# A change to a kernel

A Trainium2 kernel in raw Bass. Each change is traced through the code before it is run; then its result is given, and at the end why.

## The inputs

From the reference program:

~~~python
D_MODEL = 2048
BATCH = 1
SEQ = 256
DEPTH = 1
HEAD_DIM = 128
GRID_W = 64
Q_BLOCK = 128
EPS = 1e-6
A_HEADS = D_MODEL // (2 * HEAD_DIM)
A_KV_HEADS = A_HEADS // 4
A_GROUP = A_HEADS // A_KV_HEADS
A_ROPE_THETA = 10000.0
AXIAL_DIM = HEAD_DIM // 2
B_VDIM = 2 * HEAD_DIM
B_HEADS = D_MODEL // (2 * B_VDIM)
PARTIAL_ROPE_DIM = HEAD_DIM // 4
PARTIAL_ROPE_THETA = 500000.0
A_Q = A_HEADS * HEAD_DIM
A_KV = A_KV_HEADS * HEAD_DIM
B_QK = B_HEADS * 2 * HEAD_DIM
B_V = B_HEADS * B_VDIM
D_IN = A_Q + 2 * A_KV + 2 * B_QK + B_V
D_MIX = A_Q + B_V
D_FF = 5632
DEPTH_2 = 2
CTX_LEN = 256
POOL_WIDTH = D_MODEL // 4
CONV_WIDTH = D_MODEL // 4
NA_WIDTH = D_MODEL - POOL_WIDTH - CONV_WIDTH
MIX_WIDTH = POOL_WIDTH + NA_WIDTH + CONV_WIDTH
POOL_WINDOWS = (2, 4, 8, 16)
POOL_GROUP = POOL_WIDTH // len(POOL_WINDOWS)
NA_HEAD_DIM = 64
NA_HEADS = NA_WIDTH // NA_HEAD_DIM
NA_KH = 8
NA_KW = 16
ROPE_THETA = 10000.0
CONV_K = 31
NORM_EPS = 1e-6
LN_EPS = 1e-5
OFF_A_V = 0
def setup_inputs(seed=0):
    out = dict(first_inputs(seed))
    for name, value in second_inputs(seed + 1).items():
        if name != "x":
            out[name + "_2"] = value
    return out
def setup_inputs(seed=0):
    import zlib
    import numpy as np
    out = dict(_drawn_inputs(seed))
    spreads = {}
    factors = {'ffn1_norm': 5.081,
     'mix_norm': 3.025,
     'a_q_norm': 8.0,
     'a_k_norm': 8.0,
     'b_q_norm': 4.934,
     'b_k_norm': 4.578,
     'b_subln': 5.887,
     'ffn2_norm': 8.0,
     'out_norm': 2.875,
     'ctx_2': 2.794,
     'b_mod_2': 8.0,
     'norm_g_2': 8.0,
     'pool_scale_2': 4.243,
     'na_rpb_2': 24.703,
     'conv_dw_b_2': 57.762,
     'conv_ln_g_2': 42.021,
     'conv_ln_b_2': 64.0,
     'conv_pw_b_2': 60.247,
     'final_norm_g_2': 21.201}
    for name, (base, spread) in spreads.items():
        noise = np.random.default_rng([zlib.crc32(name.encode()), seed]).standard_normal(out[name].shape)
        drawn = base * np.exp(spread * noise) if base else spread * noise
        out[name] = __import__('jax').numpy.asarray(drawn.astype(out[name].dtype))
    for name, factor in factors.items():
        out[name] = (out[name] * factor).astype(out[name].dtype)
    return out
~~~

## The kernel

This version passes the check below. Parts that the changes do not touch are left out, as marked.

~~~python
from contextlib import ExitStack
import numpy as np
import concourse.bass as bass
from concourse import mybir
F32 = mybir.dt.float32
F32R = mybir.dt.float32r
ACT = mybir.ActivationFunctionType
ALU = mybir.AluOpType
AX = mybir.AxisListType.X
P = 128
D = 2048
KT = D // P
L = 256
CH = 512
# ... lines 15 to 18 left out
HD = 128
# ... lines 20 to 22 left out
NA_H, NA_D = 16, 64
GRID = 64
RPB_R, RPB_C = 15, 31
# ... lines 26 to 34 left out
def rope_tables():
    t = np.arange(L, dtype=np.float32)
    rows, cols = np.floor(t / GRID).astype(np.float32), (t % GRID).astype(np.float32)
# ... lines 38 to 41 left out
    def pair(dim):
        r, c = table(rows, dim, 10000.0), table(cols, dim, 10000.0)
        return [np.concatenate([r[k], c[k]], 1) for k in range(2)]
    a = pair(64)
    b = table(t, 32, 500000.0)
    n = [np.tile(m, (1, 2)) for m in pair(32)]
# ... lines 48 to 56 left out
def bias_rows(rpb):
    q, k = np.arange(GRID)[:, None], np.arange(GRID)[None, :]
    first = np.clip(q - 8, 0, GRID - 16)
    cols = np.clip(k - q + RPB_C // 2, 0, RPB_C - 1)
    rows = np.arange(6)[None, :] + 5 - np.arange(2)[:, None]
    b = rpb[:, :, rows[:, None, :, None], cols[None, :, None, :]]
# ... lines 63 to 67 left out
def build(nc, a, out, xs_dram):
    ctx = ExitStack()
    with ctx:
        sem_names = """raw0 raw1 raw2 raw3 hi_made lo_made pieces_used acc_done acc_taken tp_done tg_full tg_hi
            tg_lo ss_made var_made sd_made const_in rows_in cols_made cols_taken gate_act dve_step
# ... lines 73 to 79 stand in the diff
        base = (nc.sbuf_base + 63) // 64 * 64
        top = [base]
        def at(name, offset, shape, dt=F32):
            top[0] = max(top[0], base + offset + 4 * int(np.prod(shape[1:])))
            return nc.alloc_sbuf_tensor_at(name, shape, dt, offset=base + offset)
        K1 = 1024
# ... lines 86 to 88 left out
        H = 32 * K1
        Q = 96 * K1
        h1 = [at("h1_hi", H, [P, KT, L], F32R), at("h1_lo", H + 16 * K1, [P, KT, L], F32R)]
        x1 = at("x1", H + 48 * K1, [P, 2, D])
        zst = at("zst", H, [P, KT, 2 * L])
# ... lines 94 to 97 left out
        oT_hi = at("oT_hi", H + 32 * K1, [P, KT, L], F32R)
        oT_lo = [at(f"oT_lo{k}", Q + (20 + 8 * k) * K1, [P, KT // 2, L], F32R) for k in range(2)]
        cb = [at("cb0", Q + 96 * K1, [P, 2, KH]), at("cb1", H + 40 * K1, [P, 2, KH])]
        mw = at("mw", H + 32 * K1, [P, 2, KH])
# ... lines 102 to 118 left out
        hT = [at("hT_hi", H, [P, KT, 2 * L], F32R), at("hT_lo", H + 32 * K1, [P, KT, 2 * L], F32R)]
# ... lines 120 to 124 left out
        qkvg = at("qkvg", Q, [P, 4, 4, 2 * CH])
# ... lines 126 to 131 left out
        fgain = at("fgain", Q + 64 * K1, [P, D])
        yT = at("yT", Q + 64 * K1, [P, 4, 2, YW])
        cv = at("cv", Q + 73 * K1, [P, 4, 2 * L])
        ya = at("ya", Q + 83 * K1, [P, 4, CH])
# ... lines 136 to 142 stand in the diff
        rn = at("rn", H + 18 * K1, [P, 2, 2, P])
        zb = at("zb", H + 31 * K1, [P, 2, CH])
        sT = at("sT", H + 35 * K1, [P, 2, CH])
        cpw = at("cpw", H + 23 * K1, [P, 4, CH])
        cpb = at("cpb", H + 21 * K1, [P, CH])
        ball = at("ball", H + 39 * K1, [P, NA_H * 6 * GRID + L])
        bias = ball[:, 0:NA_H * 6 * GRID].rearrange("p (h n) -> p h n", n=6 * GRID)
        nil = ball[:, NA_H * 6 * GRID:]
# ... lines 151 to 188 left out
        acc = [ctx.enter_context(nc.psum_tensor(f"acc{i}", [P, CH], F32)) for i in range(4)]
        tp = [ctx.enter_context(nc.psum_tensor(f"tp{i}", [P, CH], F32)) for i in range(2)]
        cgw = ctx.enter_context(nc.psum_tensor("cgw", [P, 2, CH], F32))
        cg = [cgw[:, i, :] for i in range(2)]
# ... lines 193 to 216 left out
        for ly in range(2):
# ... lines 218 to 257 left out
        def wait(eng, name, value):
            if not isinstance(value, int) or value > 0:
                eng.wait_ge(S[name], value)
# ... lines 261 to 282 left out
        def hi_piece(act, g):
# ... lines 284 to 286 left out
            wait(act, "pieces_used", g + 1 - RING)
            act.activation(hi[:, g % RING, :], raw_piece(g), ACT.Copy).then_inc(S["hi_made"], 1)
# ... lines 289 to 298 left out
        def chunk_pieces(pe, src, nt, p0, kts, bank, free, after=None, before=None):
# ... lines 300 to 319 left out
        def bank_done(eng, ph, nt, c, t, kts=16):
# ... lines 321 to 338 left out
        def pair_cols(lap, u, off, width):
            first = lap * P + (u * P + off)
            return slice(first, first + width)
# ... lines 342 to 367 left out
        def _(sp):
            def unit(g, src):
                wait(sp, "lo_made", 4 * ((g - RING) // 2) + g % 2 + 3 if g >= RING else 0)
                sp.dma_start(raw[:, g % RING, :].rearrange("p (j n) -> p j n", j=2), src).then_inc(S[f"raw{g % RING}"], 16)
            def mod_load(n):
                wait(sp, "mod_done", n - 1)
                ly, m = divmod(n, MODS)
                cols = slice(m // 2 * P, (m // 2 + 1) * P)
# ... lines 376 to 414 left out
            for ly in range(2):
# ... lines 416 to 418 left out
                wait(sp, "acc_taken", phases[f"ca{ly}"].taken)
# ... lines 420 to 429 left out
                sp.dma_start(cpw[:], a["conv_pw_2"][ly].rearrange("(k p) n -> p k n", p=P)).then_inc(S["cf_in"], 16)
                sp.dma_start(cpb[:], row_bc(a["conv_pw_b_2"][ly:ly + 1, :], CH)).then_inc(S["cf_in"], 16)
# ... lines 432 to 444 left out
        def _(act):
# ... lines 446 to 474 left out
            def square(junk, src, dst):
                wait(act, "sq_made", squares[0])
# ... lines 477 to 503 left out
            def gate_up(ph, ly, extra):
                def u_hi(c, f):
                    act.wait_ge(S["tp_done"], ph.groups + 2 * c + f + 1)
                    act.activation(uT[0][:, 4 * c + 2 * f:4 * c + 2 * f + 2, :], tp[f][:].rearrange("p (k n) -> p k n", n=L),
                                   ACT.Copy).then_inc(S["tg_hi"], 1)
                for c in range(FC):
# ... lines 510 to 515 left out
                    wait(act, "tp_done", ph.groups + 2 * c)
                    for t in range(2):
                        gate_done(act, ph, c, 0, t)
                        act.activation(ub[:, t], acc[t][:], ACT.Silu, scale=rs[:, t:t + 1]).then_inc(S["gate_act"], 1)
# ... lines 520 to 558 left out
            def exps(q):
                act.wait_ge(S["m_ready"], q + 1)
                if 2 <= q < 10:
                    act.wait_ge(S["cg_done"], q - 1)
                elif q >= 12:
                    act.wait_ge(S["cg_done"], 9 + (q - 12) // 2)
# ... lines 565 to 571 left out
            def pt_copy(k):
                act.wait_ge(S["cg_done"], k + 1)
                if k >= 2:
                    act.wait_ge(S["o_done"], k - 1)
                act.activation(pt1[:, k % 2], tp[0][:].rearrange("p (k n) -> p k n", n=L),
                               ACT.Copy).then_inc(S["cg_taken"], 1)
            def head_hi(q):
                act.wait_ge(S["o_done"], q + 1)
                act.activation(oT_hi[:, q, :], tp[1][:, 0:L], ACT.Copy).then_inc(S["oh_hi"], 1)
            head_squares = [0]
            def head_square(pos, t, h):
                n = head_squares[0]
                wait(act, "hq_made", n - 7)
# ... lines 585 to 588 left out
            def at1_side(s):
# ... lines 590 to 604 left out
                for g in now(T_AT, s - 5):
                    act.wait_ge(S["tq_done"], g + 1)
                    c0 = TG[g][2]
                    act.activation(qkT[:, c0:c0 + 2, :], cg[TG[g][3]][:].rearrange("p (k n) -> p k n", n=L),
                                   ACT.Copy).then_inc(S["tq_taken"], 1)
# ... lines 610 to 620 left out
                for h in now((155, 156, 166, 167), s):
                    act.wait_ge(S["tp_done"], g0 + h + 1)
                    act.activation(oT_hi[:, 8 + 2 * h:10 + 2 * h, :], cg[h % 2][:].rearrange("p (k n) -> p k n", n=L),
                                   ACT.Copy).then_inc(S["tg_hi"], 1)
# ... lines 625 to 689 left out
            def ca0_side(c, j):
# ... lines 691 to 694 left out
                if j in (5, 7):
                    t = (5, 7).index(j)
                    act.wait_ge(S["rs_made"], 5)
                    act.activation(x4[:, t], x1[:, t], ACT.Copy, scale=zs[:, t:t + 1]).then_inc(S["x4_in"], 1)
# ... lines 699 to 713 left out
            cgs = 12
            for ly in range(2):
                nt = NT[ly]
                z_side = (ca0_side, ca1_side)[ly]
                def ca_side(c, j, ly=ly, nt=nt, z_side=z_side):
# ... lines 719 to 727 left out
                    if c == 3 and j in (2, 3, 8, 9):
# ... lines 729 to 732 left out
                        act.activation(yT[:, k, 0:nt // 2, PAD:PAD + L],
                                       tp[k % 2][:, 0:nt * P].rearrange("p (s n) -> p s n", n=L),
                                       ACT.Copy).then_inc(S["yt_taken"], 1)
                    if c == 3 and j in (11, 12, 15, 16):
                        g = (11, 12, 15, 16).index(j)
                        act.wait_ge(S["pl_done"], 4 * ly + g + 1)
                        act.activation(pdT[:, g, 0:nt * P], cg[g % 2][:, 0:nt * P], ACT.Copy).then_inc(S["pl_taken"], 1)
# ... lines 740 to 743 left out
                    if c == 0 and 5 <= j < 5 + nt:
                        act.wait_ge(S["acc_taken"], phases[f"ca{ly}"].taken + 5 * nt)
                        act.activation(gC[:, j - 5], ca[:, 2, j - 5], ACT.Silu).then_inc(S["gc_made"], 1)
                for k, (nm_, _, n_, _) in enumerate(SEGS[ly]):
# ... lines 748 to 763 stand in the diff
                    k = (4 if ly else 0) + t
                    act.wait_ge(S["cz_done"], k + 1)
                    if t >= 2:
                        act.wait_ge(S["pw_done"], k - 1)
                    for c in range(4):
                        ins = act.activation(sT[:, t % 2, c * P:(c + 1) * P], cg[t % 2][:, c * P:(c + 1) * P], ACT.Silu,
# ... lines 770 to 778 stand in the diff
                        act.activation(pr[:, u % 2], pr[:, u % 2], ACT.Exp, bias=nm[:, u % 2, 0:1], scale=-1.0,
                                       accum_out=sm[:, u % 2, 0:1]).then_inc(S["p_made"], 1)
                    else:
                        for t in range(2):
                            ins = act.activation(pr[:, u % 2, t * L:(t + 1) * L], acc[u % 2][:, t * L:(t + 1) * L],
# ... lines 784 to 786 left out
                def na_pt(lap, u):
                    act.wait_ge(S["pt_done"], lap * U + (u0 + u + 1))
                    act.wait_ge(S["o_done"], lap * U + (12 + max(u0 + u - 1, 0)))
# ... lines 790 to 803 stand in the diff
                na_laps(act, step, nt)
                units += 8 * U
                cgs += 16
                def o_hi(n, ly=ly, nt=nt):
                    ph = phases[f"mx{ly}"]
                    act.wait_ge(S["tp_done"], ph.turns + n + 1)
                    act.activation(hT[0][:, kt_of(n), 0:nt * P], o_bank(nt, n), ACT.Copy).then_inc(S["tg_hi"], 1)
                def o2_side(c, j, ly=ly, nt=nt):
                    if c == 0 and j < 16:
                        o_hi(j)
                    for i in gate_at(nt, c, j - 6):
                        who, k = strip_of(nt, i)
                        act.wait_ge(S["gs_done"], 8 * ly + i + 1)
                        act.activation(gatb[:, who, k * CH:(k + 1) * CH], cg[i % 2][:], ACT.Copy).then_inc(S["gs_taken"], 1)
# ... lines 818 to 840 left out
            act.activation(x4[:, 0], x4[:, 0], ACT.Copy, scale=zs[:, 0:1]).then_inc(S["y_made"], 1)
# ... lines 842 to 845 left out
        def _(dve):
            link = Link(dve, S["dve_step"])
# ... lines 848 to 852 left out
            def sum_squares(nt):
# ... lines 854 to 857 left out
                dve.tensor_scalar(rs[:, 0:nt], ss[:, 0:nt], 1.0 / D, EPS, ALU.mult, ALU.add).then_inc(S["var_made"], 1)
# ... lines 859 to 870 left out
            def modulation(ly, c):
# ... lines 872 to 878 left out
                dve.scalar_tensor_tensor(out=mA[:, c], in0=mA[:, c], scalar=1.0, in1=vec[:, (3 + ly) * KT:(4 + ly) * KT],
                                         op0=ALU.add, op1=ALU.mult).then_inc(S["mods_made"], 1)
# ... lines 881 to 888 left out
            def z_diag(a, n):
                dve.wait_ge(S["rs_made"], norms[0])
                dve.tensor_tensor(sdg[:, 0:n], ident[:].unsqueeze(1).broadcast_to([P, n, P]),
                                  zs[:, a:a + n].unsqueeze(2).broadcast_to([P, n, P]), ALU.mult).then_inc(S["s_diag"], 1)
            def z_full(ph, src, n, streams):
                f0 = ph.fulls + later(streams)
                wait(dve, "tg_lo", ph.groups - ph.fulls + f0 + n - 1)
                cols = slice(streams[0] * L, (streams[-1] + 1) * L)
                dve.tensor_tensor(tm2[:, n % 2, cols], src[:, kt_of(n), cols], cg[0][:, cols], ALU.mult)\
                   .then_inc(S["tg_full"], 1)
            def z_lo(ph, n, streams):
                kt = kt_of(n)
                dve.wait_ge(S["tg_hi"], ph.groups + later(streams) + n + 1)
                for who in streams:
                    cols = slice(who * L, (who + 1) * L)
# ... lines 904 to 907 left out
            def mod_part(n):
# ... lines 909 to 911 left out
                wait(dve, "mod_done", n)
# ... lines 913 to 918 left out
            def gate_up(ph, gates, ly, extra):
                def u_lo(c, f):
                    cols = slice(4 * c + 2 * f, 4 * c + 2 * f + 2)
# ... lines 922 to 939 left out
            def down_proj(ph, ly, after):
                for c in range(4):
# ... lines 942 to 947 left out
                    for t in range(2):
                        bank_done(dve, ph, 2, c, t, DK)
                        xv = x1[:, t, c * CH:(c + 1) * CH]
                        dve.scalar_tensor_tensor(out=xv, in0=acc[2 * (c % 2) + t][:], scalar=0.5, in1=xv, op0=ALU.mult,
                                                 op1=ALU.add).then_inc(S["acc_taken"], 1)
# ... lines 953 to 967 left out
            dve.tensor_copy(vec[:], acc[0][:, 0:NV]).then_inc(S["cols_taken"], 1)
# ... lines 969 to 1010 left out
            def axial_tables(k):
                g = gbc[:, k].rearrange("p (b s n) -> p b s n", b=2, s=2)
                dve.tensor_tensor(tA[:, k, 0], ropa[:, 0], both_tiles(gbc[:, k], HD), ALU.mult)
                for t in range(2):
                    dst, sn = (v.rearrange("p (b s n) -> p b s n", b=2, s=2) for v in (tA[:, k, 1, t], ropa[:, 1, t]))
# ... lines 1016 to 1027 left out
            def swapped(pos, t):
                nh, k, x = 4 if pos else 2, int(pos in (0, 3, 5)), qk_src(pos, t)
                for hf in range(2):
                    if pos < 3:
                        xv, rv = (v.rearrange("p (h b s n) -> p h b s n", b=2, s=2, n=32) for v in (x, rp2[:, 0:nh * HD]))
                        sn = tA[:, k, 1, t].rearrange("p (b s n) -> p b s n", b=2, s=2)[:, :, hf, :]
                        ins = dve.tensor_tensor(rv[:, :, :, hf, :], xv[:, :, :, 1 - hf, :],
                                                sn.unsqueeze(1).broadcast_to([P, nh, 2, 32]), ALU.mult)
                    else:
                        d0, d1 = 16 * hf, 16 * (1 - hf)
                        xv, rv = x.rearrange("p (h n) -> p h n", n=HD), rp2[:, 0:nh * 32].rearrange("p (h n) -> p h n", n=32)
# ... lines 1039 to 1041 left out
            def rotated(pos, t):
                nh, k, x = 4 if pos else 2, int(pos in (0, 3, 5)), qk_src(pos, t)
                xv = x.rearrange("p (h n) -> p h n", n=HD)
# ... lines 1045 to 1053 left out
            def k_scaled(pos, t):
                nh, c0 = (2, 0) if pos == 0 else (4, 4 * pos - 2)
                xv = qk_src(pos, t).rearrange("p (h n) -> p h n", n=HD)
# ... lines 1057 to 1179 left out
            def x_add(c, t):
                xv = x1[:, t, c * CH:(c + 1) * CH]
                dve.tensor_tensor(xv, acc[2 * (c % 2) + t][:], xv, ALU.add).then_inc(S["acc_taken"], 1)
# ... lines 1183 to 1205 left out
            def d2_side(c, j):
# ... lines 1207 to 1213 left out
                if c == 3 and j == 32:
                    z_sums(4, 6, 4)
                    dve.tensor_scalar(zv[:, 4:6], zv[:, 4:6], 1.0 / D, EPS, ALU.mult, ALU.add).then_inc(S["var_made"], 1)
# ... lines 1217 to 1225 left out
            dve.scalar_tensor_tensor(out=zv[:, 2:4], in0=zv[:, 0:2], scalar=EPS, in1=zv[:, 2:4], op0=ALU.mult,
                                     op1=ALU.add).then_inc(S["var_made"], 1)
# ... lines 1228 to 1264 left out
            for ly in range(2):
                nt = NT[ly]
                def ca_take(i, t, ly=ly):
                    if i == 0 and t == 0:
                        dve.wait_ge(S["xs_out"], 16 * (ly + 1))
                    dve.tensor_copy(ca[:, CA[i][1], t], acc[t][:]).then_inc(S["acc_taken"], 1)
                z_side = (ca0_side, ca1_side)[ly]
                def ca_side(c, j, ly=ly, nt=nt, z_side=z_side):
# ... lines 1273 to 1277 left out
                    if c == 3 and j in (4, 5, 6, 7):
                        k = 4 * ly + j - 4
                        dve.tensor_scalar(cv[:, j - 4], ones[:, 0:1].broadcast_to([P, 2 * L]), cvec[:, k:k + 1], None,
                                          ALU.mult).then_inc(S["conv_step"], 1)
                    if c == 4 and j in (9, 10, 14, 15)[:nt]:
# ... lines 1283 to 1287 left out
                        link(dve.tensor_tensor(ya[:, t], cg[t % 2][:], psc[:], ALU.mult))
# ... lines 1289 to 1292 left out
                for nm_, c0, n_, snt in SEGS[ly]:
                    def tap(i, s, c0=c0):
                        j = i + c0
                        dve.wait_ge(S["conv_step"], j * 16 + (132 * ly + s + 1))
                        c, kk = s % 4, s // 4
                        yv = yT[:, c, 0:ns_, bass.ds(j * 4 + kk, L)]
                        av = cv[:, c, 0:nt * P].rearrange("p (s n) -> p s n", n=L)
                        dve.scalar_tensor_tensor(out=av, in0=yv, scalar=dw[:, ly, bass.ds(j * 16 + s, 1)], in1=av,
                                                 op0=ALU.mult, op1=ALU.add).then_inc(S["conv_step"], 1)
                    def take4(i, t, c0=c0):
                        dve.tensor_copy(qkvg[:, c0 // 2, t, bass.ds(i * CH, CH)], acc[t][:]).then_inc(S["acc_taken"], 1)
                    stream(phases[f"s{ly}{nm_}"], n_, snt, take4, extra=tap)
                for t in range(nt):
                    dve.wait_ge(S["cf_done"], (4 if ly else 0) + t + 1)
                    link(dve.bn_stats(bn[:, t], acc[t][:]))
                for t in range(nt):
                    ins = dve.bn_aggr(mv[:, t], bn[:, t])
                link(ins)
                dve.tensor_scalar(sv[:, 0:nt], mv[:, 0:nt, 1], LN_EPS, None, ALU.add).then_inc(S["z_made"], 1)
                dve.wait_ge(S["cf_sd"], ly + 1)
                link(dve.reciprocal(sv[:, 0:nt], sv[:, 0:nt]))
                U = 6 if nt == 4 else 4
                u0, kinds = units, kinds_of(nt)
# ... lines 1316 to 1338 stand in the diff
                        e, t = kinds[u % U]
                        if u % U == 0:
                            dve.wait_ge(S["bias_in"], 64 * (ly + 1))
                            dve.wait_ge(S["nil_made"], ly + 1)
# ... lines 1343 to 1345 left out
                        dve.tensor_tensor_reduce(pr[:, u % 2].rearrange("p (s n) -> p s n", n=L),
                                                 acc[u % 2][:].rearrange("p (s n) -> p s n", n=L), both, -1.0, 3e38, ALU.add,
                                                 ALU.min, nm[:, u % 2, 0:1]).then_inc(S["m_ready"], 1)
                    else:
                        link(dve.tensor_reduce(mx[:, u % 2], acc[u % 2][:].rearrange("p (t n) -> p t n", n=L), AX,
                                               ALU.max))
                        dve.tensor_scalar(nm[:, u % 2], mx[:, u % 2], -1.0, None, ALU.mult).then_inc(S["m_ready"], 1)
                def na_sum(lap, u):
                    dve.wait_ge(S["p_made"], lap * U + (16 + u0 + u + 1))
                    dve.wait_ge(S["o_taken"], lap * U + (ot0 + u - 1))
                    link(dve.reciprocal(rr[:, u % 2], sm[:, u % 2]) if kinds[u % U][1] == 2 else
                         dve.reciprocal(rr[:, u % 2, 0:1], sm[:, u % 2, 0:1]))
                def na_out(lap, u):
                    e, t = kinds[u % U]
                    dve.wait_ge(S["o_done"], lap * U + (12 + u0 + u + 1))
                    for k, tt in enumerate((2, 3) if t == 2 else (t,)):
                        gv = qkvg[:, 3, tt, pair_cols(lap, u // U, e * NA_D, NA_D)]
                        ins = dve.scalar_tensor_tensor(out=gv, in0=acc[2 + u % 2][:, k * NA_D:(k + 1) * NA_D],
                                                       scalar=rr[:, u % 2, k:k + 1], in1=gv, op0=ALU.mult, op1=ALU.mult)
# ... lines 1365 to 1387 stand in the diff
                        cols = slice(k * L, (k + 1) * L)
                        ins = dve.tensor_tensor(r2[k], tp[t % 2][:, cols], cpb[:, cols], ALU.add)
                    link(ins)
                    for k in range(2):
                        cols = slice(k * L, (k + 1) * L)
                        ins = dve.tensor_tensor(gC[:, t, cols], r2[k], gC[:, t, cols], ALU.mult)
                    ins.then_inc(S["yc_made"], 1)
                for t in range(nt):
                    if t >= 2:
                        dve.wait_ge(S["cz_done"], (4 if ly else 0) + t - 1)
                    dve.tensor_scalar(zb[:, t % 2], acc[t][:], mv[:, t, 0:1], sv[:, t:t + 1], ALU.subtract,
# ... lines 1399 to 1410 stand in the diff
                na_max(0, 0)
                na_max(0, 1)
                na_laps(dve, step, nt)
                units += 8 * U
                def o_low(n, ly=ly, nt=nt):
                    dve.wait_ge(S["tg_hi"], phases[f"mx{ly}"].groups + n + 1)
                    cols = slice(0, nt * P)
                    dve.tensor_tensor(hT[1][:, kt_of(n), cols], o_bank(nt, n), hT[0][:, kt_of(n), cols].bitcast(F32),
# ... lines 1419 to 1421 left out
                def add_gated(i, t, ly=ly, nt=nt):
                    cols = bass.ds(i * CH, CH)
# ... lines 1424 to 1428 left out
                    dve.tensor_tensor(tm2[:, t % 2], acc[t][:], gatb[:, t // 2, cols], ALU.mult)\
# ... lines 1430 to 1432 left out
                    xv = x4[:, t, cols]
                    dve.tensor_tensor(xv, tm2[:, t % 2], xv, ALU.add).then_inc(S["acc_taken"], 1)
                def o2_side(c, j, ly=ly, nt=nt):
                    if c == 0 and j < 16:
                        o_low(j)
                    for i in gate_at(nt, c, j):
                        who, k = strip_of(nt, i)
                        wait(dve, "gs_done", 8 * ly + i - 1)
# ... lines 1441 to 1459 left out
                dve.tensor_scalar(zv[:, 0:2], zv[:, 0:2], 1.0 / D, EPS, ALU.mult, ALU.add).then_inc(S["var_made"], 1)
# ... lines 1461 to 1471 left out
            dve.tensor_scalar(zv[:, 0:2], zv[:, 0:2], 1.0 / D, EPS, ALU.mult, ALU.add).then_inc(S["var_made"], 1)
# ... lines 1473 to 1477 left out
        def _(pe):
# ... lines 1479 to 1482 left out
            def z_turn(src, t0, d0):
                for f in range(2):
                    z_turned[0] += 1
                    wait(pe, "zt_taken", z_turned[0] - 2)
                    for k in range(2):
                        for t in range(2):
                            cols = slice(d0 + (2 * f + k) * P, d0 + (2 * f + k + 1) * P)
# ... lines 1490 to 1495 left out
            def begin(ph):
                pe.wait_ge(S["tg_lo"], ph.groups)
                wait(pe, "acc_taken", ph.taken)
            def x_turn(ph, c, ready=None):
                if ready:
                    ready()
                for f in range(2):
                    wait(pe, "tg_lo", ph.groups + 2 * c + f - 1 if c else ph.groups)
# ... lines 1504 to 1510 left out
            def gate_up(ph, nph, gates, turn):
# ... lines 1512 to 1521 left out
                for c in range(FC):
                    p0 = ph.pieces + 32 * c
                    for j in range(32):
# ... lines 1525 to 1528 left out
                        for t in range(2):
                            if kt == 0 and c == 0:
                                wait(pe, "acc_taken", ph.taken - 3 + 2 * half + t)
# ... lines 1532 to 1555 left out
            def stream(ph, src, chunks, nt, before):
                for c in range(chunks):
                    chunk_pieces(pe, src, nt, ph.pieces + 16 * c, 16, acc,
                                 lambda t, c=c: wait(pe, "acc_taken", ph.taken + nt * (c - 1) + t + 1 if c else
                                                     ph.taken + min(t + 1 - before, 0)))
            def stream2(ph, src, chunks, after, ready=None):
                for c in range(chunks):
                    def free(t, c=c):
                        wait(pe, "acc_taken", ph.taken + 2 * (c - 2) + t + 1)
# ... lines 1565 to 1577 left out
            pe.transpose(acc[0][:, 0:NV], vrow[:], ident[0:NV, 0:NV]).then_inc(S["cols_made"], 1)
# ... lines 1579 to 1628 left out
            def turn_p(k, pv):
# ... lines 1630 to 1632 left out
                else:
                    pe.wait_ge(S["cg_taken"], k)
# ... lines 1635 to 1637 left out
                ins.then_inc(S["cg_done"], 1)
            def head_values(q):
                pe.wait_ge(S["cg_taken"], q + 1)
                wait(pe, "oh_lo", q)
# ... lines 1642 to 1645 left out
            def diff_values(h):
                pe.wait_ge(S["cg_taken"], 9 + h)
# ... lines 1648 to 1689 left out
            for c, kt0, n in O_PARTS:
# ... lines 1691 to 1694 left out
                for k in range(n):
                    kt = kt0 + kt_of(k)
                    pe.wait_ge(S["lo_made"], ph.pieces + i + 1)
                    for t in range(2):
                        if kt == 0:
                            pe.wait_ge(S["acc_taken"], ph.taken + (-1, -3, 1, 3)[c] + t)
                        tt = slice(t * P, (t + 1) * P)
# ... lines 1702 to 1741 left out
            units, cgs = 0, 12
            for ly in range(2):
                nt = NT[ly]
                def ca_side(c, j, ly=ly, nt=nt):
                    if ly:
                        ca1_side(c, j)
                    if (c, j) == (2, 13) or (c, j) == (3, 3):
                        c0 = 0 if c == 2 else 2
                        pe.wait_ge(S["glu_made"], 4 * ly + nt)
                        wait(pe, "zt_taken", z_turned[0])
# ... lines 1752 to 1770 left out
                    if c == 4 and j in (4, 5, 10, 11)[:nt]:
# ... lines 1772 to 1776 left out
                        for g in range(4):
                            ins = pe.matmul(cg[t % 2][:, g * P:(g + 1) * P], pdT[:, g, t * P:(t + 1) * P], wpool[:, g, :],
# ... lines 1779 to 1787 left out
                fill(cg[0], 4)
                pe.wait_ge(S["conv_step"], 132 * (ly + 1))
                pe.wait_ge(S["yt_taken"], 4 * (ly + 1))
                for t in range(nt):
                    pe.wait_ge(S["acc_taken"], phases[f"mx{ly}"].taken - nt + t + 1)
                    for c in range(4):
                        ins = pe.transpose(acc[t][:, c * P:(c + 1) * P], cv[:, c, t * P:(t + 1) * P], ident[:])
                    ins.then_inc(S["cf_done"], 1)
                def normed_turn(t):
                    pe.wait_ge(S["z_made"], (5 if ly else 0) + t + 2)
                    if t >= 2:
                        pe.wait_ge(S["s_made"], (4 if ly else 0) + t - 1)
                    for c in range(4):
                        ins = pe.transpose(cg[t % 2][:, c * P:(c + 1) * P], zb[:, t % 2, c * P:(c + 1) * P], ident[:])
                    ins.then_inc(S["cz_done"], 1)
                def pointwise(t):
                    k = (4 if ly else 0) + t
                    pe.wait_ge(S["s_made"], k + 1)
                    if t >= 2:
                        pe.wait_ge(S["yc_made"], k - 1)
                    for c in range(4):
                        ins = pe.matmul(tp[t % 2][:], sT[:, t % 2, c * P:(c + 1) * P], cpw[:, c, :], start=(c == 0),
                                        stop=(c == 3))
# ... lines 1811 to 1836 stand in the diff
                    for j in range(4):
                        src = pr[:, u % 2, j * P:(j + 1) * P] if kinds[u % U][1] < 2 else \
                            pr[:, u % 2, (j % 2) * L + j // 2 * P:(j % 2) * L + j // 2 * P + P]
                        ins = pe.transpose(tp[u % 2][:, j * P:(j + 1) * P], src, ident[:])
                    ins.then_inc(S["pt_done"], 1)
                def na_values(lap, u):
# ... lines 1843 to 1845 left out
                    for k in range(1 if t < 2 else 2):
                        js = range(4) if t < 2 else range(2)
                        for j in js:
                            lh = pt[:, u % 2, j * P:(j + 1) * P] if t < 2 else \
                                pt[:, u % 2, j * L + k * P:j * L + (k + 1) * P]
                            ins = pe.matmul(acc[2 + u % 2][:, k * NA_D:(k + 1) * NA_D], lh,
                                            qkvg[:, 2, j if t < 2 else 2 + j, pair_cols(lap, u // U, e * NA_D, NA_D)],
# ... lines 1853 to 1862 stand in the diff
                fill(cg[0], 6)
                normed_turn(0)
                for t in range(nt):
                    if t + 1 < nt:
                        normed_turn(t + 1)
                    if t == 0:
# ... lines 1869 to 1876 stand in the diff
                na_turn(0, 0)
                na_laps(pe, step, nt)
                units += 8 * U
                cgs += 16
                pe.wait_ge(S["pt_taken"], units)
                ring = 8 // nt
                def o_turn(n, ly=ly, nt=nt, ring=ring, units=units):
# ... lines 1884 to 1888 left out
                    for t in range(nt):
                        src = ya[:, t, kt * P:(kt + 1) * P] if kt < 4 else gC[:, t, (kt - 12) * P:(kt - 11) * P] \
                            if kt >= 12 else qkvg[:, 3, t, (kt - 4) * P:(kt - 3) * P]
# ... lines 1892 to 1895 left out
                def o2_side(c, j, ly=ly, nt=nt, ring=ring, o_turn=o_turn):
                    if c == 0 and j + ring < 16:
                        o_turn(j + ring)
                    for i in gate_at(nt, c, j - 1):
                        pe.wait_ge(S["gate_diag"], 8 * ly + i + 1)
                        wait(pe, "gs_taken", 8 * ly + i - 1)
                        pe.matmul(cg[i % 2][:], ones[:], dg[:, i % 2], start=True, stop=True).then_inc(S["gs_done"], 1)
# ... lines 1903 to 1924 left out
        def _(pool):
            def gain_load(c):
                wait(pool, "w_made", 2 * c)
# ... lines 1928 to 1950 left out
            for ly in range(2):
# ... lines 1952 to 1957 left out
                if ly == 1:
                    pool.wait_ge(S["conv_step"], 132)
                    pool.wait_ge(S["tg_full"], phases["n41"].fulls + 16 + 6)
# ... lines 1961 to 1967 stand in the diff
    return [(e, t) for e in range(2) for t in ((0, 1, 2) if nt == 4 else (0, 1))]
def kernel(**inputs):
    import concourse.bacc as bacc
# ... lines 1971 to 1977 left out
    arrays.update(cosa=cosa, sina=sina, cosb=cosb, sinb=sinb, cosn=cosn, sinn=sinn, pmat=pool_matrices(),
                  ident=np.eye(P, dtype=np.float32))
# ... lines 1980 to 1986 left out
~~~

## The check

Each version is built for the chip and then run in the instruction-level simulator with its race detector on. The run must end, and the outputs must be finite and agree with the reference within bounds. A version can fail by a data race, a semaphore race, a deadlock, NaN or inf, wrong values, a read of memory that it has not written, or a refusal by the build. The simulator fills memory that was never written with NaN and refuses most reads of bytes that still belong to an earlier tile. The race detector takes semaphore waits and drains, with what follows from them, as order. Queue order serves between TensorE's matmuls and transposes, except in the row-tile case below; on another engine it does not order a compute instruction's write after an earlier compute instruction's read, whatever the distance. It also counts as data races, when nothing orders them, two engines on one PSUM bank and 32-partition quadrant, reads included; two matmuls from different row tiles of one tiling mode into one bank and quadrant; and two Pool instructions in which different Q7 cores both read or both write the same 16 partitions, the cores being counted from each operand's start partition. A wait on an engine's compute instruction covers its earlier compute instructions. Most reads of SBUF or PSUM bytes last written under another tensor's name are refused, padding included.

## Change 1, to the kernel above

~~~diff
--- before.py
+++ after.py
@@ -73,7 +73,7 @@
              x_in0 x_in1 x_in2 x_in3 sq_made oh_hi oh_lo rope_in roped qk_ss qk_sd cg_done cg_taken s_done m_ready p_made pn_made
             o_done o_taken lam_e ob_made x4_in xs_out ctx_in c_raw modw0 modw1 mod_done silu_c
             ca_const_in glu_made gates_made yt_done yt_taken pl_done pl_taken py_done py_taken pad_made
-            conv_step cf_in cf_done z_made cz_done s_made pw_done yc_made na_in bias_in nil_made
+            conv_step cf_in cf_done z_made cz_done s_made pw_done yc_made na_in bias_in nil_made zero_made q1_taken rot_made
             st_dve st_act pt_done pt_taken gs_done gs_taken x4r_in fin_in y_out gate_diag rs_made cf_sd zt_done zt_taken w_made og_in s_diag sbc_done mods_made y1_made sig_made ag_made gc_made hq_made tq_done tq_taken
             tmp_made y_made""".split()
         S = {n: ctx.enter_context(nc.semaphore(n)) for n in sem_names}
@@ -136,7 +136,10 @@
         gC = at("gC", Q + 91 * K1, [P, 4, CH])
         dg = at("dg", Q + 83 * K1, [P, 2, CH])
         st = at("st", H, [P, 8, P])
-        T = at("T", H + 4 * K1, [P, 2 * CH])
+        Tq = [[at("Tq00", H + 4 * K1, [P, CH]), at("Tq01", Q + 81 * K1, [P, CH])],
+              [at("Tq10", H + 31 * K1, [P, CH]), at("Tq11", H + 33 * K1, [P, CH])]]
+        Tk = [at("Tk0", H + 6 * K1, [P, CH]), at("Tk1", H + 35 * K1, [P, CH])]
+        rot = at("rot", Q + 64 * K1, [P, 2, 2, 2, P])
         pr = at("pr", H + 8 * K1, [P, 2, CH])
         pt = at("pt", H + 12 * K1, [P, 2, CH])
         ropn = at("ropn", H + 16 * K1, [P, 2, 2, P])
@@ -748,16 +751,16 @@
                     stream(phases[f"s{ly}{nm_}"].pieces, n_, after=gate_c if k == 0 else None)
                 U = 6 if nt == 4 else 4
                 u0, kinds = units, kinds_of(nt)
-                def stage_ctx(lap, n):
-                    act.wait_ge(S["cg_done"], lap * 2 + (cgs + 2 * n))
-                    cols = pair_cols(lap, n, 0, P)
+                def stage_ctx(p):
+                    act.wait_ge(S["cg_done"], cgs + 2 * p)
+                    cols = slice(p * P, (p + 1) * P)
                     ins = act.activation(st[:, 4:6], qkvg[:, 1, 2:4, cols], ACT.Copy)
                     if nt == 4:
                         ins = act.activation(st[:, 6:8], qkvg[:, 0, 2:4, cols], ACT.Copy)
                     ins.then_inc(S["st_act"], 1)
                 act.wait_ge(S["acc_taken"], phases[f"mx{ly}"].taken)
                 act.activation(qkvg[:, 3, 0:nt], qkvg[:, 3, 0:nt], ACT.Silu).then_inc(S["gates_made"], 1)
-                stage_ctx(0, 0)
+                stage_ctx(0)
                 act.wait_ge(S["z_made"], (5 if ly else 0) + 1)
                 act.activation(sv[:, 0:nt], sv[:, 0:nt], ACT.Sqrt).then_inc(S["cf_sd"], 1)
                 for t in range(nt):
@@ -770,9 +773,11 @@
                                              scale=cvec[:, 8 + 4 * ly + c:9 + 4 * ly + c],
                                              bias=cvec[:, 16 + 4 * ly + c:17 + 4 * ly + c])
                     ins.then_inc(S["s_made"], 1)
-                def take_k(lap, n):
-                    act.wait_ge(S["cg_done"], lap * 2 + (cgs + 2 * n + 2))
-                    act.activation(T[:, CH:2 * CH], cg[1][:], ACT.Copy).then_inc(S["cg_taken"], 1)
+                def take_k(p):
+                    act.wait_ge(S["cg_done"], cgs + 2 * p + 2)
+                    if p == 1:
+                        act.wait_ge(S["pw_done"], (4 if ly else 0) + nt)
+                    act.activation(Tk[p % 2][:], cg[1][:], ACT.Copy).then_inc(S["cg_taken"], 1)
                 def na_exp(lap, u):
                     act.wait_ge(S["m_ready"], lap * U + (16 + u0 + u + 1))
                     if kinds[u % U][1] < 2:
@@ -790,14 +795,14 @@
                     act.activation(pt[:, u % 2], tp[u % 2][:], ACT.Copy).then_inc(S["pt_taken"], 1)
                 def step(lap, k, end):
                     if k == 1 and end > U:
-                        stage_ctx(lap, 1)
+                        stage_ctx(lap + 1)
+                    if k == U - 2 and end > U:
+                        take_k(lap + 1)
                     if k + 1 < end:
                         na_exp(lap, k + 1)
-                    if k == U - 2 and end > U:
-                        take_k(lap, 1)
                     if k < end:
                         na_pt(lap, k)
-                take_k(0, 0)
+                take_k(0)
                 na_exp(0, 0)
                 na_exp(0, 1)
                 na_pt(0, 0)
@@ -1316,23 +1321,31 @@
                 ot0 = B_HEADS + u0
                 dve.wait_ge(S["acc_taken"], phases[f"mx{ly}"].taken)
                 cg0 = 12 + 16 * ly
-                def rope(lap, n, s):
-                    if s == 0:
-                        dve.wait_ge(S["cg_done"], lap * 2 + (cg0 + 2 * n))
-                    xv = qkvg[:, s, 0:2, pair_cols(lap, n, 0, P)]
-                    link(dve.tensor_tensor(rn[:, 0], xv, ropn[:, 0], ALU.mult))
-                    xh, rh, sh = (v.rearrange("p t (b h n) -> p t b h n", h=2, n=16) for v in (xv, rn[:, 1], ropn[:, 1]))
-                    for hf in range(2):
-                        link(dve.tensor_tensor(rh[:, :, :, hf, :], xh[:, :, :, 1 - hf, :], sh[:, :, :, hf, :], ALU.mult))
-                    ins = dve.tensor_tensor(st[:, 2 * s:2 * s + 2], rn[:, 0], rn[:, 1], ALU.add)
-                    if s == 0:
-                        link(ins)
+                def rope(p, r):
+                    xv = qkvg[:, 0:2, 0:2, p * P:(p + 1) * P]
+                    cv_, sn = (ropn[:, i].unsqueeze(1).broadcast_to([P, 2, 2, P]) for i in range(2))
+                    if r == 0:
+                        wait(dve, "st_dve", 8 * ly + p)
+                        dve.tensor_tensor(rot[:, 0], xv, cv_, ALU.mult).then_inc(S["rot_made"], 1)
+                    elif r < 3:
+                        hf = r - 1
+                        xh, sh = (v.rearrange("p s t (b h n) -> p s t b h n", h=2, n=16) for v in (xv, rot[:, 1]))
+                        sn_h = ropn[:, 1].rearrange("p t (b h n) -> p t b h n", h=2, n=16)
+                        for i in range(2):
+                            ins = dve.tensor_tensor(sh[:, i, :, :, hf, :], xh[:, i, :, :, 1 - hf, :], sn_h[:, :, :, hf, :],
+                                                    ALU.mult)
+                        ins.then_inc(S["rot_made"], 1)
                     else:
-                        ins.then_inc(S["st_dve"], 1)
-                def take_q(lap, n):
-                    dve.wait_ge(S["cg_done"], lap * 2 + (cg0 + 2 * n + 1))
-                    dve.tensor_scalar(T[:, 0:nt * P], cg[0][:, 0:nt * P], NA_D ** -0.5, None,
+                        dve.wait_ge(S["rot_made"], 3 * (8 * ly + p + 1))
+                        dve.wait_ge(S["cg_done"], cg0 + 2 * p)
+                        dve.tensor_tensor(st[:, 0:4].rearrange("p (s t) n -> p s t n", s=2), rot[:, 0], rot[:, 1],
+                                          ALU.add).then_inc(S["st_dve"], 1)
+                def take_q(p):
+                    dve.wait_ge(S["cg_done"], cg0 + 2 * p + 1)
+                    dve.tensor_scalar(Tq[p % 2][0][0:NA_D, 0:nt * P], cg[0][0:NA_D, 0:nt * P], NA_D ** -0.5, None,
                                       ALU.mult).then_inc(S["cg_taken"], 1)
+                    dve.tensor_scalar(Tq[p % 2][1][NA_D:P, 0:nt * P], cg[0][NA_D:P, 0:nt * P], NA_D ** -0.5, None,
+                                      ALU.mult).then_inc(S["q1_taken"], 1)
                 def na_max(lap, u):
                     dve.wait_ge(S["s_done"], lap * U + (16 + u0 + u + 1))
                     if kinds[u % U][1] < 2:
@@ -1365,23 +1378,22 @@
                     ins.then_inc(S["o_taken"], 1)
                 def step(lap, k, end):
                     na_sum(lap, k - 1)
-                    if k == 1 and end > U:
-                        rope(lap, 1, 0)
+                    if k == U - 2 and end > U:
+                        take_q(lap + 1)
                     if k + 1 < end:
                         na_max(lap, k + 1)
-                    if k == U - 2 and end > U:
-                        take_q(lap, 1)
+                    if lap == 0 and k == 1:
+                        rope(1, 3)
+                    if lap < 6:
+                        for r in ((0,) if k == U - 3 else (1, 2) if k == U - 1 else (3,) if k == U else ()):
+                            rope(lap + 2, r)
                     na_out(lap, k - 1)
-                    if k == 1 and end > U:
-                        rope(lap, 1, 1)
                 dve.wait_ge(S["gc_made"], 4 * ly + nt)
                 def conv_gate(t):
                     if t == 0:
                         dve.wait_ge(S["cf_in"], 32 * (ly + 1))
                     dve.wait_ge(S["pw_done"], (4 if ly else 0) + t + 1)
-                    if t == 0:
-                        dve.wait_ge(S["st_dve"], 8 * ly + 1)
-                    else:
+                    if t:
                         dve.wait_ge(S["yc_made"], (4 if ly else 0) + t)
                     r2 = rn[:, 0].rearrange("p t n -> p (t n)"), rn[:, 1].rearrange("p t n -> p (t n)")
                     for k in range(2):
@@ -1399,12 +1411,14 @@
                                       ALU.mult).then_inc(S["z_made"], 1)
                     if t == 1:
                         dve.wait_ge(S["na_in"], 32 * (ly + 1))
-                        rope(0, 0, 0)
-                        rope(0, 0, 1)
+                        for r in range(4):
+                            rope(0, r)
                     if t >= 2:
                         conv_gate(t - 2)
                 conv_gate(nt - 2)
-                take_q(0, 0)
+                take_q(0)
+                for r in range(3):
+                    rope(1, r)
                 conv_gate(nt - 1)
                 dve.wait_ge(S["yc_made"], (4 if ly else 0) + nt)
                 dve.wait_ge(S["gates_made"], ly + 1)
@@ -1811,26 +1825,32 @@
                     ins.then_inc(S["pw_done"], 1)
                 U = 6 if nt == 4 else 4
                 u0, kinds = units, kinds_of(nt)
-                def staged(lap, n):
-                    pe.wait_ge(S["st_dve"], lap + (8 * ly + n + 1))
-                    pe.wait_ge(S["st_act"], lap + (8 * ly + n + 1))
-                    pe.wait_ge(S["cg_taken"], lap * 2 + (cgs + 2 * n))
+                def staged(p):
+                    pe.wait_ge(S["st_dve"], 8 * ly + p + 1)
+                    pe.wait_ge(S["st_act"], 8 * ly + p + 1)
+                    pe.wait_ge(S["cg_taken"], cgs + 2 * p)
+                    wait(pe, "q1_taken", 8 * ly + p)
                     for m, tiles in enumerate(((0, 1, 6, 7)[:nt], (2, 3, 4, 5))):
                         for k, tt in enumerate(tiles):
                             ins = pe.transpose(cg[m][:, k * P:(k + 1) * P], st[:, tt], ident[:])
                         ins.then_inc(S["cg_done"], 1)
                 def na_scores(lap, u):
                     e, t = kinds[u % U]
-                    r = slice(e * NA_D, (e + 1) * NA_D)
+                    pair = lap + u // U
+                    q, kk = Tq[pair % 2][e], Tk[pair % 2]
+                    if u % U == U // 2:
+                        pe.wait_ge(S["q1_taken"], 8 * ly + pair + 1)
                     if u % U == 0:
+                        if pair == 1:
+                            pe.wait_ge(S["zero_made"], 4 * ly + 4)
                         pe.wait_ge(S["cg_taken"], lap * 2 + (cgs + 2 * (u // U) + 2))
                     pe.wait_ge(S["p_made"], lap * U + (16 + u0 + u - 1))
                     if t < 2:
-                        ins = pe.matmul(acc[u % 2][:], T[r, t * P:(t + 1) * P], T[r, CH:2 * CH], start=True, stop=True)
+                        ins = pe.matmul(acc[u % 2][:], q[:, t * P:(t + 1) * P], kk[:], start=True, stop=True)
                     else:
                         for tt in range(2):
-                            ins = pe.matmul(acc[u % 2][:, tt * L:(tt + 1) * L], T[r, L + tt * P:L + (tt + 1) * P],
-                                            T[r, CH + L:2 * CH], start=True, stop=True)
+                            ins = pe.matmul(acc[u % 2][:, tt * L:(tt + 1) * L], q[:, L + tt * P:L + (tt + 1) * P],
+                                            kk[:, L:2 * L], start=True, stop=True)
                     ins.then_inc(S["s_done"], 1)
                 def na_turn(lap, u):
                     pe.wait_ge(S["p_made"], lap * U + (16 + u0 + u + 1))
@@ -1853,10 +1873,10 @@
                                             start=(j == 0), stop=(j == js[-1]))
                     ins.then_inc(S["o_done"], 1)
                 def step(lap, k, end):
+                    if k == U - 2 and end > U:
+                        staged(lap + 1)
                     if k + 1 < end:
                         na_scores(lap, k + 1)
-                    if k == U - 2 and end > U:
-                        staged(lap, 1)
                     if k < end:
                         na_turn(lap, k)
                     na_values(lap, k - 1)
@@ -1869,8 +1889,9 @@
                         pe.wait_ge(S["cf_in"], 32 * (ly + 1))
                     if t == nt - 1:
                         pe.wait_ge(S["s_made"], (4 if ly else 0) + nt)
-                        staged(0, 0)
+                        staged(0)
                     pointwise(t)
+                pe.wait_ge(S["zero_made"], 4 * ly + 2)
                 na_scores(0, 0)
                 na_scores(0, 1)
                 pe.wait_ge(S["yc_made"], (4 if ly else 0) + nt)
@@ -1961,7 +1982,15 @@
                 pool.memset(yT[:, :, :, 0:PAD], 0.0).then_inc(S["pad_made"], 1)
                 pool.memset(yT[:, :, :, PAD + L:YW], 0.0).then_inc(S["pad_made"], 1)
                 pool.wait_ge(S["na_in"], 32 * (ly + 1))
-                pool.memset(nil, 0.0).then_inc(S["nil_made"], 1)
+                for n in range(2):
+                    if n:
+                        pool.wait_ge(S["cz_done"], 4 if ly == 0 else 6)
+                    pool.memset(Tq[n][0][NA_D:P, :], 0.0).then_inc(S["zero_made"], 1)
+                    pool.memset(Tq[n][1][0:NA_D, :], 0.0).then_inc(S["zero_made"], 1)
+                    pool.wait_ge(S["zero_made"], 4 * ly + 2 * n + 2)
+                    if n == 0:
+                        pool.memset(nil, 0.0).then_inc(S["nil_made"], 1)
+                        pool.wait_ge(S["nil_made"], ly + 1)
             pool.wait_ge(S["tg_lo"], phases["o21"].groups)
             pool.dma_start(fgain[:], row_bc(a["final_norm_g_2"], D)).then_inc(S["fin_in"], 16)
 def kinds_of(nt):
~~~

### Trace

1. The hunks, in order.
- Semaphores: adds `zero_made`, `q1_taken`, `rot_made`.
- SBUF: `T` becomes `Tq00` (H+4K), `Tq01` (Q+81K), `Tq10` (H+31K), `Tq11` (H+33K), `Tk0` (H+6K), `Tk1` (H+35K), each [128,512] fp32 = 2 KiB per partition. `rot` is [P,2,2,2,P] = 4 KiB at Q+64K.
- ACT: `stage_ctx(p)` and `take_k(p)` take a pair index; `take_k(1)` waits on `pw_done`; `take_k` moves ahead of `na_exp`.
- DVE: `rope(p, r)` in four parts through `rot`; `take_q` writes two 64-partition halves; `step` is reordered; `conv_gate` loses its `st_dve` wait; `rope(1, 0..2)` enters the prologue.
- PE: `staged(p)` waits on `q1_taken` and moves ahead of `na_scores`; the score matmuls use all 128 partitions; waits on `zero_made`.
- Pool: four memsets of the unused `Tq` halves; the `nil` memset moves between them.

2. Overlaps. `Tq10` and `Tq11` cover H+31K..35K, which is `zb` ([P,2,512] = 4 KiB). `Tk1` covers H+35K..37K, which is `sT[:, 0]`. `Tq00` and `Tk0` cover the old `T`, H+4K..8K. `rot` covers Q+64K..68K, inside `yT`. `cv` runs Q+73K..81K (4×512×4 B) and `ya` starts at Q+83K, so `Tq01` fills the gap Q+81K..83K exactly. No tensor passes an earlier top.

3. Loop form. `p * P:(p + 1) * P`, `pair % 2` and `if lap < 6` need `lap` as a Python integer. The body of `na_laps` is left out, so this cannot be settled. The trace takes `lap` = 0..7 and `k` = 1..U, with `end` > U on all laps but the last.

4. Constants. The `cz_done` wait is 4 for ly=0 and 6 for ly=1, and `k = (4 if ly else 0) + t`, so nt = 4, then 2, and U = 6, then 4. The Pool wait for n=1 therefore follows every `normed_turn` transpose that reads `zb`. Those follow the `z_made` writes of `zb`. The memsets of `Tq10` and `Tq11` are ordered.

5. Zero halves and operands. Pool writes `Tq[n][0][64:128]` and `Tq[n][1][0:64]`; DVE writes the opposite partitions. Both Pool memsets start at core 0 when counted from their start partition, but partitions 64..127 and 0..63 are disjoint. The pair n=0, the `nil` memset and the pair n=1 are separated by waits on `zero_made` and `nil_made`. PE waits for `zero_made` ≥ 4ly+2 before pair 0 and ≥ 4ly+4 at pair 1. With nt=2, `t` < 2 reads only columns 0:256, which `take_q` writes. `take_q` has one PSUM input and an SBUF output on the same partitions. The zero rows cancel the other head, so the scores equal the old ones.

6. `Tk1` over `sT`. `take_k(1)` waits for `pw_done` ≥ 4 (6 for ly=1), the last `pointwise` read of `sT`. That line closes it.

7. DVE writes to `Tq10` and `Tq11` over `zb`. `take_q(1)` waits for `cg_done` ≥ cg0+3, which comes from `staged(1)` on PE, after all `normed_turn` transposes. A wait on an engine's compute instruction covers its earlier compute instructions.

8. `rot` write-after-read. `rope(p, 0)` waits for `st_dve` ≥ 8ly+p, the increment of `rope(p-1, 3)`, the last reader of `rot`. Parts 1 and 2 follow that wait. For p=0, ly=0 the value is 0 and the wait is skipped. The prior readers are the `tap` instructions on `yT`. DVE waited on `cf_done`, which follows PE's wait for `conv_step` ≥ 132, so they are covered. Part 3 waits for `rot_made` ≥ 3(8ly+p+1): 3 for p=0, 24 for p=7, 27 for ly=1 p=0, at three increments per pair.

9. Schedule of ropes, U=6. Prologue: (0,0..3), (1,0..2). Lap 0: k=1 (1,3); k=3 (2,0); k=5 (2,1), (2,2); k=6 (2,3). Lap 5 ends with (7,3). That gives 8 `st_dve` increments per layer. For U=4, (1,3) precedes (2,0) within k=1, so the `st_dve` ≥ 10 wait is met by an earlier instruction. `rope(2,3)` waits for `cg_done` ≥ cg0+4, the end of `staged(1)`, which reads `st`.

10. Deadlock? At k=U-2 PE runs `staged(lap+1)` first. It needs `st_dve` from k=U of the previous lap, `st_act` from k=1, and `cg_taken` and `q1_taken` from the previous pair. All come earlier. DVE's `take_q` and ACT's `take_k` then wait on it; `take_k(1)` also waits on `pw_done`, which comes earlier on PE. Overwriting `Tq[p%2]` follows `cg_done` of `staged(p)`, which is after the scores of pair p-2 on PE. No cycle shows.

11. PSUM `cg[0]` in the prologue. `take_q(0)` reads it after `cg_done` ≥ cg0+1. `staged(0)` waits on `s_made` first, after ACT's Silu reads. `staged(1)` waits for `cg_taken` ≥ cgs+2 and `q1_taken` ≥ 8ly+1, which covers both DVE reads and ACT's read of `cg[1]`. Score reads: e=0 at u%U=0 waits for `cg_taken` ≥ cgs+2·pair+2; e=1 starts at u=U//2 with the `q1_taken` wait. `cg_taken` still has two incrementers, and each waited value counts both of a pair, fenced by `staged`.

12. Removed `st_dve` wait in `conv_gate(0)`. It guarded `rn` against the old rope's reads. The rope no longer touches `rn`. For ly=1, earlier `rn` reads are covered by layer 0's `yc_made` ≥ 4 wait.

13. Pool memsets for n=0. The printed wait just ahead of them is `na_in` ≥ 32(ly+1). `Tq00` lies at H+4K, inside `hT_hi`, which the segment streams read. The passing `nil` memset at H+63K lies in `hT_lo` under the same wait, so `na_in` must follow those streams. For ly=1 that also covers layer 0's score reads of `Tq00` and `Tq01`. The SP lines for `na_in` are left out. `Tq01` at Q+81K is the open question: tensors declared in the left-out lines 126–131 (`pdT`, `ca`, `wpool` are not placed in print) may use that gap. Most of their readers run in the `ca` phase, ahead of the segment streams on PE (`gate_c` reads `ca` during the first of them). A tensor there that lives across the attention cannot be excluded.

14. `rot` against later users of Q+64K. The ly=1 `yT` pad memsets follow `tg_full` of phase n41, a later DVE count, which covers the `rot` reads. `fgain` follows `tg_lo` of o21. `yT` pads are rewritten under their own name each layer.

15. DVE access pattern rank. `rope` part 0 uses `qkvg[:, 0:2, 0:2, cols]`, three free dims, and a broadcast of the same rank. Parts 1 and 2 index `i` and `hf`, which leaves t, b, n: three free dims, with matching shapes [P,2,4,16]. All inputs start at partition 0. `st[:, 0:2]` receives q and `st[:, 2:4]` receives k, which matches the tiles in `staged`.

16. Weighing. No printed line shows an unordered access, a wrong count or a cycle. The riskiest new access is the memset of `Tq10` and `Tq11` over `zb`, closed by `pool.wait_ge(S["cz_done"], 4 if ly == 0 else 6)`. What remains rests on unseen lines: whether `na_laps` passes an integer `lap` (otherwise a build refusal), and what shares Q+81K. On the printed lines the version is expected to pass.

Verdict before the run: it passes the check (chance of passing: 62 in 100).

### Result

The version passed the check. It also gave the right result on a Trainium2 chip.

## Why change 1 passed

A near version failed with a data race:

~~~text
RaceCondition: Serialization hazard (Pool instruction with Q7 core 4 writing SBUF partitions 64-79 then Pool instruction with Q7 core 0 writing SBUF partitions 64-79): the earlier instruction is Pool instruction #31 and engine Pool is only synchronized with Pool instructions through #30 when the current instruction issues; two Q7 cores both reading, or both writing, the same 16 SBUF partitions at the same time can corrupt data and hang the Pool engine (seen on trn2 hardware). Make the Pool engine wait for the earlier instruction's completion before it issues the current one.
Earlier instruction:
[cut]
~~~

From that version to this one:

~~~diff
--- before.py
+++ after.py
@@ -1991,4 +1991,5 @@
                     if n == 0:
                         pool.memset(nil, 0.0).then_inc(S["nil_made"], 1)
+                        pool.wait_ge(S["nil_made"], ly + 1)
             pool.wait_ge(S["tg_lo"], phases["o21"].groups)
             pool.dma_start(fgain[:], row_bc(a["final_norm_g_2"], D)).then_inc(S["fin_in"], 16)
~~~

The tightest spot is the Pool queue. Counting cores from each operand's start partition, `pool.memset(Tq[n][0][NA_D:P, :], 0.0)` has core 0 writing partitions 64-79. `pool.memset(nil, 0.0)` starts at partition 0, so core 4 writes them there.

The deciding rule comes from the check and the message: two Pool instructions whose different cores write the same 16 partitions need a completion wait or an explicit drain between them, even on different bytes.

The wait for `zero_made` at 4·ly+2 orders the `nil` memset after the n=0 pair. `pool.wait_ge(S["nil_made"], ly + 1)` orders the n=1 pair after it. The near version lacks that second wait. Its `cz_done` wait counts PE transposes, and no printed line makes them follow `nil_made`. The message (core 4, then core 0, synchronized only through #30) therefore names the `nil` memset as #31 and the `Tq[1][0]` memset as the current one. In the starting kernel the printed Pool memsets all begin at partition 0, so their cores match.

The Trainium skill's "GPSIMD Engine Reference" agrees that consecutive Pool instructions do not fence the cores. The near version on a chip: not run.

The trace in hindsight. Step 5 decided it: it counted cores from the start partition and named the `zero_made` and `nil_made` waits. Step 16 instead ranked the memset of `Tq10` and `Tq11` over `zb`, closed by the `cz_done` wait, as riskiest.

Step 10 is false for lap 0: "`st_dve` from k=U of the previous lap". `staged(1)` takes it from `rope(1, 3)` at k=1 of lap 0.

Steps 3 and 13 rested on left-out lines, and step 13's "`na_in` must follow those streams" was inferred from the passing `nil` memset. No step checked the `yT` pad memsets against the following `Tq[0][0]` memset, where the only printed wait is `na_in`. The pass settles these for the run: the build accepted `lap`, and neither Q+81K nor that pair was flagged.

To carry over. When a change adds Pool memsets that start at a nonzero partition, compare each with the Pool instructions before and after it. Where different cores write the same 16 partitions, find a wait that covers the earlier instruction, or an explicit drain, even if the tensors differ.
